# A change to a kernel

A Trainium2 kernel in Tile. Each change is traced through the code before it is run; then its result is given, and at the end why.

## The inputs

From the reference program:

~~~python
D_MODEL = 2048
BATCH = 1
SEQ = 256
DEPTH = 2
MIX_WIDTH = D_MODEL
DN_HEADS = 8
DN_HEAD_DIM = (MIX_WIDTH // 2) // DN_HEADS
DN_WIDTH = DN_HEADS * DN_HEAD_DIM
CONV_K = 4
CHUNK = 64
AT_HEAD_DIM = 64
AT_Q_HEADS = (MIX_WIDTH - DN_WIDTH) // AT_HEAD_DIM
AT_KV_HEADS = 2
AT_WIDTH = AT_Q_HEADS * AT_HEAD_DIM
AT_KV_WIDTH = AT_KV_HEADS * AT_HEAD_DIM
WINDOW = 128
ROPE_THETA = 10000.0
COL_SIZES = (3 * DN_WIDTH, DN_WIDTH, DN_HEADS, DN_HEADS, AT_WIDTH, AT_KV_WIDTH, AT_KV_WIDTH)
IN_COLS = 3 * DN_WIDTH + DN_WIDTH + 2 * DN_HEADS + AT_WIDTH + 2 * AT_KV_WIDTH
FFN_DIM = ((8 * D_MODEL + 3 * 256 - 1) // (3 * 256)) * 256
N_MOD = 6
EPS = 1e-6
kernel_name = "hybrid_deltanet_swa_sink_adaln_block"
_drawn_inputs = setup_inputs
def setup_inputs(seed: int = 0) -> dict:
    key = jax.random.key(seed)
    ks = jax.random.split(key, 20)
    f32 = jnp.float32
    nrm = lambda k, shp, s: jax.random.normal(k, shp, f32) * s
    return {
        "x": nrm(ks[0], (BATCH, SEQ, D_MODEL), 1.0),
        "c": nrm(ks[1], (BATCH, D_MODEL), 1.0),
        "ln_mix": 1.0 + nrm(ks[2], (DEPTH, D_MODEL), 0.02),
        "ln_ffn": 1.0 + nrm(ks[3], (DEPTH, D_MODEL), 0.02),
        "w_ada": nrm(ks[4], (DEPTH, D_MODEL, N_MOD * D_MODEL), D_MODEL ** -0.5),
        "b_ada": nrm(ks[5], (DEPTH, N_MOD * D_MODEL), 0.02),
        "w_in": nrm(ks[6], (DEPTH, D_MODEL, IN_COLS), D_MODEL ** -0.5),
        "dn_conv_w": nrm(ks[7], (DEPTH, CONV_K, 3 * DN_WIDTH), CONV_K ** -0.5),
        "dn_a_log": jnp.log(jax.random.uniform(ks[8], (DEPTH, DN_HEADS), f32, 1.0, 16.0)),
        "dn_dt_bias": jnp.log(jnp.expm1(jax.random.uniform(ks[9], (DEPTH, DN_HEADS), f32, 0.001, 0.1))),
        "dn_norm_w": 1.0 + nrm(ks[10], (DEPTH, DN_HEAD_DIM), 0.02),
        "attn_sinks": nrm(ks[11], (DEPTH, AT_Q_HEADS), 0.5),
        "w_out": nrm(ks[12], (DEPTH, MIX_WIDTH, D_MODEL), MIX_WIDTH ** -0.5),
        "w_gate_up": nrm(ks[13], (DEPTH, D_MODEL, 2 * FFN_DIM), D_MODEL ** -0.5),
        "w_down": nrm(ks[14], (DEPTH, FFN_DIM, D_MODEL), FFN_DIM ** -0.5),
        "ln_final": 1.0 + nrm(ks[15], (D_MODEL,), 0.02),
    }
def setup_inputs(seed=0):
    import zlib
    import numpy as np
    out = dict(_drawn_inputs(seed))
    spreads = {}
    factors = {'ln_mix': 3.748,
     'ln_ffn': 3.098,
     'dn_norm_w': 6.136,
     'attn_sinks': 42.515,
     'ln_final': 7.824}
    for name, (base, spread) in spreads.items():
        noise = np.random.default_rng([zlib.crc32(name.encode()), seed]).standard_normal(out[name].shape)
        drawn = base * np.exp(spread * noise) if base else spread * noise
        out[name] = __import__('jax').numpy.asarray(drawn.astype(out[name].dtype))
    for name, factor in factors.items():
        out[name] = (out[name] * factor).astype(out[name].dtype)
    return out
~~~

## The kernel

This version passes the check below. Parts that the changes do not touch are left out, as marked.

~~~python
import numpy as np
import concourse.bass as bass
import concourse.tile as tile
from concourse import mybir
F32 = mybir.dt.float32
F32R = mybir.dt.float32r
AF = mybir.ActivationFunctionType
ALU = mybir.AluOpType
PSUM = bass.MemoryType.PSUM
D, T, L, H, NH, FT = 2048, 256, 2, 8, 16, 44
KT = D // 128
NF, NB = 22, 2
EPS = 1e-6
NACT, NMID = 30, 8
NEG = -1e30
AHEAD, BATCH = 2, 4
JOBS = [("ak", 0), ("av", 0)] + [("aq", h) for h in range(AHEAD)]
for _h in range(BATCH):
    JOBS += [("k", _h), ("q", _h)] + [("aq", AHEAD + _h // 2)] * (_h % 2)
for _h in range(H):
    JOBS += [("v", _h), ("z", _h)]
    for _n in range(BATCH, H):
        if _n - BATCH == _h:
            JOBS += [("k", _n), ("q", _n), ("aq", _n)]
EARLY = [(kind, h) for kind, h in JOBS if kind in ("ak", "av", "aq", "k", "q") or (kind == "v" and h < 2)]
TILES = EARLY + [job for job in JOBS if job not in EARLY]
GROUPS = ((0, 2), (2, 4), (4, 6), (6, 10), (10, 16))
FIRST = 10
COLS = (1, 0, 2, 4)
ROWS = [(0, m) for m in (2, 4, 3, 5) if m not in COLS] + [(1, m) for m in (1, 0, 2, 4, 3, 5)]
class Cols:
    def __init__(self):
        self.n, self.at = 0, {}
    def add(self, name, n):
        self.at[name] = (self.n, n)
        self.n += n
CONST = Cols()
for _n, _w in (
    ("ident", 128), ("triX", 256), ("sel", 8), ("ls", 128), ("amask", 256), ("cos", 256), ("sin", 256),
    ("own", 128), ("id16", 16), ("bm", 8), ("m16", 8),
):
    CONST.add(_n, _w)
PAR = Cols()
PAR.add("ln_final", 16)
for _l in range(L):
    for _n, _w in (("ln_mix", 16), ("ln_ffn", 16), ("conv", 96), ("norm_w", 1), ("sink", 16), ("a_log", 8), ("dt", 8)):
        PAR.add(f"{_n}{_l}", _w)
def constants():
    p = np.arange(128)[:, None]
    j = np.arange(128)[None, :]
    out = {"sel": p % 32 == np.arange(8)[None, :], "ident": p == j, "triX": np.concatenate([j >= p, np.ones((128, 128))], 1), "ls": p > j}
    own = np.where(j <= p, 0.0, NEG)
    out["amask"] = np.concatenate([np.where(j > p, 0.0, NEG), own], 1)
    inv = 10000.0 ** (-np.arange(32, dtype=np.float32) * np.float32(2.0) / np.float32(64))
    ang = np.arange(T, dtype=np.float32)[None, :] * inv.astype(np.float32)[np.arange(128) % 32][:, None]
    out["cos"] = np.cos(ang.astype(np.float64))
    out["sin"] = np.sin(ang.astype(np.float64)) * np.where(p % 64 < 32, -1.0, 1.0)
    b16 = p // 16 == np.arange(128)[None, :] // 16
    out["own"], out["bm"] = -1.0 * (b16 & (p < j)), b16[:, ::16]
    out["id16"] = p % 16 == np.arange(16)[None, :]
    n = np.arange(8)[None, :] % 4
    out["m16"] = -1.0 * ((p // 32 == n) & (p // 16 % 2 == 1))
    return np.concatenate([np.asarray(out[k], np.float32) for k in CONST.at], 1)
P_, D_, A_, G_, N_ = "tensor", "vector", "scalar", "gpsimd", None
class Timed:
    PRICE = {"vector": (95, 1.07), "scalar": (125, 0.83), "gpsimd": (120, 2.3)}
    def __init__(self, nc):
        self.nc, self.floor, self.end, self.count = nc, 0, 0, 0
        self.form = None
        self.clock = {e: 0 for e in ("tensor", "vector", "scalar", "gpsimd")}
        for e in self.clock:
            setattr(self, e, Engine(self, e))
        self.loads = 0
    def dma(self, out, in_, after=0):
        n = 4
        for d in out.shape:
            n *= d
        self.loads = max(self.loads, self.clock["tensor"], after) + n / 350
        self.nc.sync.dma_start(out=out, in_=in_)
        return self.loads + 2000
    def carry(self, out, in_):
        self.nc.sync.dma_start(out=out, in_=in_)
        self.count += 1
        self.end = max(self.end, self.floor)
    def price(self, e, op, a, k):
# ... lines 86 to 100 left out
        t = first + rest * n
        for name in ("scalar", "scalar1", "scalar2", "bias", "scale"):
            if not isinstance(k.get(name, 0.0), (int, float, type(None))):
                t += 65
# ... lines 105 to 109 left out
    def charge(self, e, op, a, k):
        t = max(self.clock[e], self.floor) + self.price(e, op, a, k)
        self.clock[e] = t
        self.end = max(self.end, t)
        self.count += 1
class Engine:
    def __init__(self, timed, name):
        self.timed, self.name, self.real = timed, name, getattr(timed.nc, name)
    def __getattr__(self, op):
        f = getattr(self.real, op)
        def call(*a, **k):
            self.timed.charge(self.name, op, a, k)
            return f(*a, **k)
        return call
class Held:
    def __init__(self, ap, drop):
        self.ap, self.drop = ap, drop
JOIN = 4, 2
HEADS = {"pm": 3, "psm": 5}, {"w3": 5, "B": 6, "z": 3, "dn": 2, "ry": 2}
FFN = {"pr": 2, "psm": 4}, {"mid": NMID}
START = HEADS[0], {"ry": 1, "wx": 8}
STAGE_TOO = {"ak", "vT", "U", "W", "V", "dy", "av", "junk", "yn", "qi", "ui", "uc", "mc", "hi", "y16", "wy"}
class Build:
    def __init__(self, nc, sb, tc):
        self.nc, self.sb, self.tc = nc, sb, tc
        self.k = self.stage = 0
        self.st = self.ps = None
        self.tiles = self.banks = {}
        self.free = {"act": NACT, "cv": 4, "do": 2, "th": 2, "kq": 3, "n2": 6}
        self.free["head"] = 2
        self.total = dict(self.free)
    def lay(self, stage):
        banks, tiles = stage or ({}, {})
        same = banks is self.banks
        for tag in list(self.tiles) + list(self.banks) * (not same):
            assert self.free.pop(tag) == self.total.pop(tag), tag
        for pool in (self.st, self.ps)[: 1 if same else 2]:
            if pool is not None:
                pool.__exit__(None, None, None)
        self.tiles, self.mine = tiles, set(tiles) | STAGE_TOO
        self.free.update(tiles)
        self.total.update(tiles)
        if stage:
            self.st = self.tc.tile_pool(name=f"st{self.stage}", bufs=1)
            self.stp = self.st.__enter__()
        if not same:
            self.banks = banks
            self.free.update(banks)
            self.total.update(banks)
            if stage:
                self.ps = self.tc.tile_pool(name=f"ps{self.stage}", bufs=1, space=PSUM)
                self.pool = self.ps.__enter__()
        self.stage += 1
    def take(self, tag, phase, n=1):
        while self.free[tag] < n:
            yield N_
        self.free[tag] -= n
        yield phase
    def give(self, tag, n=1):
        self.free[tag] += n
        assert self.free[tag] <= self.total[tag], tag
    def t(self, tag, shape, dt=F32, bufs=None):
        self.k += 1
        pool = self.stp if tag in self.mine else self.sb
        return pool.tile(shape, dt, tag=tag, name=f"{tag}_{self.k}", bufs=self.total.get(tag, bufs))
    def bank(self, tag="psm"):
        self.k += 1
        n = 1024 if tag == "pr" else 512
        return self.pool.tile([128, n], F32, tag=tag, name=f"{tag}_{self.k}", bufs=self.total[tag])
class Steps:
    HOP, SLACK = 300, 600
    def __init__(self, nc):
        self.nc, self.live, self.pump, self.idle = nc, [], lambda: None, lambda: None
    def add(self, gen, rank=1, phase=N_):
        self.live.append([gen, phase, self.now() + self.HOP, rank])
    def start(self, gen, rank):
        nc = self.nc
        nc.floor, nc.end = self.now(), 0
        phase = next(gen)
        self.live.append([gen, phase, nc.end + self.HOP, rank])
        nc.floor = 0
    def now(self):
        return self.nc.clock["tensor"]
    def room(self, engine, slack=SLACK):
        return self.nc.clock[engine] <= self.now() + slack
# ... lines 195 to 210 left out
    def tick(self):
        self.run((P_, N_))
        self.pump()
        self.run((D_, A_, G_, N_))
        self.idle()
    def wait(self):
        n = self.nc.count
        self.tick()
        if self.nc.count == n:
            self.nc.clock["tensor"] += 100
            self.stuck += 1
            assert self.stuck < 10000
        else:
            self.stuck = 0
    stuck = 0
    def grab(self, b, tag):
        while not b.free[tag]:
            self.wait()
        b.free[tag] -= 1
    def drain(self):
        while self.live:
            self.wait()
class Weights:
    AHEAD, SPLIT, BUFS = 6, 5, 4
    def __init__(self, b):
        self.b, self.nc = b, b.nc
        self.units, self.parts, self.marks = [], [], {}
        self.loaded = self.nsplit = self.p = 0
        self.tiles, self.freed, self.ready, self.cur = {}, {}, {}, []
        self.tags = {}
    def add(self, src, n):
        u = len(self.units)
        self.units.append((src, n))
        self.parts += [(u, lo, min(n, lo + 4)) for lo in range(0, n, 4)]
    def mark(self, name):
        self.marks[name] = len(self.units)
    def tile(self, src):
        for u in range(2):
            self.add(src[:, u * 1024 : u * 1024 + 1024], 8)
    def across(self, src, lo, hi):
        self.add(src[:, :, lo * 128 : hi * 128].rearrange("i p c -> p i c"), src.shape[0] * (hi - lo))
    def quad(self, pairs):
        for lo in range(0, KT, 4):
            for src in pairs:
                self.across(src, lo, lo + 4)
    def unit(self):
        return self.parts[min(self.p, len(self.parts) - 1)][0]
    def tag(self, u):
        return "wy" if u < self.marks["mix0"] and u % 2 else "w"
    def room(self):
        u = self.loaded
        return sum(self.tag(v) == self.tag(u) for v in self.tiles) < self.BUFS
    def load(self, upto):
        while self.loaded < min(upto, len(self.units)) and self.room():
            u = self.loaded
            src, n = self.units[u]
            tag = self.tag(u)
            before = self.tags.setdefault(tag, [])
            before.append(u)
            w = self.b.t(tag, [128, 1024], bufs=self.BUFS)
            to = w[:, : n * 128]
            if len(src.shape) == 3:
                to = to.rearrange("p (i c) -> p i c", i=src.shape[1])
            freed = self.freed.get(before[-1 - self.BUFS], 0) if len(before) > self.BUFS else 0
            self.tiles[u] = (w, self.nc.dma(to, src, freed))
            self.loaded += 1
    def split(self, upto, force=True):
        nc, b = self.nc, self.b
        while self.nsplit < min(upto, len(self.parts)):
# ... lines 280 to 306 left out
    def here(self):
        u = self.unit()
        return (
            self.cur or self.p in self.ready or (u < self.loaded and self.tiles[u][1] <= self.nc.clock["tensor"])
        )
    def part(self):
        self.split(self.p + 1)
        self.p += 1
        return self.ready.pop(self.p - 1)
    def block(self):
        if not self.cur:
            self.cur = self.part()
        return self.cur.pop(0)
def trunk(tc, xT, bada, c, c_col, par, con, w_in, w_ba, w_ada0, w_ada, w_out, w_gu, w_dn, out):
    nc = Timed(tc.nc)
    with (
        tc.tile_pool(name="sb", bufs=1) as sb,
        tc.manual_schedule(),
    ):
        b = Build(nc, sb, tc)
        b.lay(START)
        S = Steps(nc)
        pr = b.t("par", [128, PAR.n])
        cn = b.t("con", [128, CONST.n])
        x = b.t("x", [128, KT, T])
        cs = b.t("cs", [128, D])
        cc = b.t("cc", [128, KT])
        mod = b.t("mod", [128, L, 96])
        def wide(a):
            return CONST.at[a][0]
        nc.dma(cc, c_col)
        nc.gpsimd.memset(cs[:, 0 : KT * 32 + 32], 0.0)
        nc.dma(mod, bada)
        nc.dma(pr, par)
        nc.dma(cn[:, : wide("ls")], con[:, : wide("ls")])
        x_at = [nc.dma(x[:, lo : lo + 4, :], xT[:, lo : lo + 4, :]) for lo in range(0, KT, 4)]
        def P(name, lo=0, hi=None):
            a, n = PAR.at[name]
            return pr[:, a + lo : a + (n if hi is None else hi)]
        def C(name):
            a, n = CONST.at[name]
            return cn[:, a : a + n]
        ident, triX, ls = C("ident"), C("triX"), C("ls")
        tri, ones = triX[:, 0:128], triX[:, 128:256]
        one = ones[:, 0:1]
        half_c = b.t("halfc", [128, 2, 2])
        nc.vector.memset(half_c[:, 0, :], 0.5)
        nc.vector.memset(half_c[:, 1, :], -0.5)
        W = Weights(b)
        for l in range(L):
            if l == 0:
                for lo, hi in GROUPS[:-1]:
                    n = 8 // (hi - lo)
                    for i in range(0, len(EARLY), n):
                        W.across(w_in[0, i : i + n], lo, hi)
            W.mark(f"mix{l}")
            if l > 0:
                W.quad([w_in[l, 0:2], w_in[l, 2:4]])
            for job in JOBS[4:] if l else JOBS:
# ... lines 366 to 368 left out
                else:
                    W.tile(src)
# ... lines 371 to 375 left out
            for nb in range(NB):
                for f in range(2 if nb == 0 else 0, NF):
                    for g in range(2):
                        W.tile(w_gu[l, nb * NF + f, g])
# ... lines 380 to 385 left out
        class Ada:
            BUFS = 3
            def __init__(self):
                self.todo = [(0, m, j, i) for j in range(8) for m in (1, 0) for i in range(4)]
                self.first = len(self.todo)
                self.todo += [(0, m, j, i) for m in COLS[2:] for j in range(8) for i in range(4)]
                self.cols = len(self.todo)
                self.todo += [(l, m, k, i) for l, m in ROWS for k in range(KT) for i in range(2)]
                self.last = {it[:2]: n + 1 for n, it in enumerate(self.todo)}
                self.nload = self.nstart = self.ndone = self.force = 0
                self.tiles, self.sums, self.freed, self.have = {}, {}, {}, set()
                self.busy, self.groups, self.ready = [False, False], 0, False
                self.due = [(64, W.marks["mix0"])] + [
                    (n, W.marks[at] - 6)
                    for n, at in (
                        (135, "out0"), (162, "ffn0"), (192, "down0"), (345, "mix1"), (345, "out1"), (352, "ffn1"), (384, "down1")
                    )
                ]
                self.quiet = [W.marks[at] for at in ("ffn0", "mix1", "ffn1", "end")]
            def want(self, u):
                lo_n, lo_u = self.due[0]
                for n, uu in self.due[1:]:
                    if u < uu:
                        return lo_n + int((n - lo_n) * max(0, u - lo_u) / (uu - lo_u) + 0.999)
                    lo_n, lo_u = n, uu
                return lo_n
            def room(self):
                n = self.nload - self.ndone
                return n < (b.total["wx"] if self.nload < self.first else self.BUFS)
            def load(self):
                l, m, k, i = self.todo[self.nload]
                early = self.nload < self.first
                w = b.t("wx" if early else "wada", [128, 1024], bufs=self.BUFS)
                n = self.nload - (b.total["wx"] if early else self.BUFS)
                if self.nload < self.cols:
                    src = w_ada0[COLS.index(m), k, i]
                else:
                    src = w_ada[ROWS.index((l, m)), k][:, i * 1024 : i * 1024 + 1024]
                self.tiles[self.nload] = (w, nc.dma(w, src, self.freed.get(n, 0)))
                self.nload += 1
# ... lines 426 to 473 left out
            def finish(self, m, j, size, to, half):
# ... lines 475 to 492 left out
                self.have.update((0, m, k) for k in range(2 * j, 2 * (j + size)))
            def rows(self, n):
                l, m, k, i = self.todo[n]
                w, _ = self.tiles.pop(n)
# ... lines 497 to 518 left out
            def through(self, l, m):
                self.force = self.last[l, m]
                while not all((l, m, k) in self.have for k in range(KT)):
                    S.wait()
            def loads(self, u):
                n = min(max(self.want(u + 3), self.force), len(self.todo))
                while self.nload < n and self.room():
                    self.load()
            def step(self):
                u = W.unit()
                hush = any(at - 3 <= u <= at for at in self.quiet)
                while self.ready and self.nstart < self.nload and self.tiles[self.nstart][1] <= S.now():
# ... lines 531 to 537 left out
                    self.nstart += 1
                    S.start(self.rows(n), 1)
        ada = Ada()
        first, na, nw = [], 0, 0
        for n, upto in zip([0] + [len(EARLY) * (hi - lo) // 8 for lo, hi in GROUPS[:-1]], [hi for _, hi in GROUPS]):
            m = upto * 4 - na
            both = [((i + 1) / m, 0, na + i + 1) for i in range(m)] + [((i + 0.5) / n, 1, nw + i + 1) for i in range(n)]
            first += [e[1:] for e in sorted(both)]
            na, nw = na + m, nw + n
        first.insert(40, (2, 0))
        w_of = {}
        def load_ba(l):
            b.free["kq"] -= 1
            w_of[l] = b.t("kq", [128, KT, 32])
            nc.dma(w_of[l], w_ba[l])
        def pump():
            while first:
                kind, n = first[0]
                if kind == 0 and ada.room():
                    ada.load()
                elif kind == 1 and W.room():
                    W.load(n)
                elif kind == 2 and b.free["kq"]:
                    load_ba(0)
                    nc.dma(cn[:, wide("ls") :], con[:, wide("ls") :])
                else:
                    break
                first.pop(0)
            u = W.unit()
            if not first:
                W.load(u + W.AHEAD + 1)
                ada.loads(u)
            W.split(W.p + W.SPLIT, force=False)
        def M(l, m, lo=0, hi=16):
            return mod[:, l, m * 16 + lo : m * 16 + hi]
        def mm3(q, w, a, first, last):
            wh, wl, nc.floor = w
            nc.tensor.matmul(q, wh, a[:, 0, :], start=first, stop=False)
            nc.tensor.matmul(q, wh, a[:, 1, :], start=False, stop=False)
            nc.tensor.matmul(q, wl, a[:, 0, :], start=False, stop=last)
            nc.floor = 0
        def mm2(q, w, a, first, last):
            wh, wl, nc.floor = w
            nc.tensor.matmul(q, wh, a.rearrange("p a c -> p (a c)"), start=first, stop=False)
            nc.tensor.matmul(q[:, 0:T], wl, a[:, 0, :], start=False, stop=last)
            nc.floor = 0
        def into(q, mm, acts, lo, hi):
            for k in range(lo, hi):
                S.tick()
                while acts[k] is None or not W.here():
                    S.wait()
                mm(q, W.block(), acts[k], k == lo, k == hi - 1)
        def gemm(acts, lo=0, hi=None, tag="pm"):
            S.grab(b, tag)
            q = b.bank(tag)[:, 0:T]
            into(q, mm3, acts, lo, len(acts) if hi is None else hi)
            return Held(q, lambda: b.give(tag))
        def gemm_two(acts, lo=0, hi=None, tag="pm"):
            S.grab(b, tag)
            q = b.bank(tag)
            into(q, mm2, acts, lo, len(acts) if hi is None else hi)
            return Held(q, lambda: b.give(tag))
        def gemm_pair(acts):
            S.grab(b, "pr")
            q = b.bank("pr")
            for i in range(2):
                into(q[:, i * 512 : i * 512 + 512], mm2, acts, 0, KT)
            return Held(q, lambda: b.give("pr"))
        def quad(mm, qs, make):
            for k, a in enumerate(make()):
                if k % 4 == 0:
                    ws = [W.part() for _ in range(4)]
                for i in range(4):
                    mm(qs[i], ws[i][k % 4], a, k == 0, k == KT - 1)
                W.load(W.unit() + W.AHEAD + 1)
                W.split(W.p + 1 + k % 4)
        def gemm_quad(make):
            tags = ("pm", "pm", "psm", "psm")
            for tag in tags:
                S.grab(b, tag)
            qs = [Held(b.bank(tag)[:, 0:T], lambda tag=tag: b.give(tag)) for tag in tags]
            quad(mm3, [q.ap for q in qs], make)
            return qs
        def pair_quad(make):
            for _ in range(2):
                S.grab(b, "pr")
            qs = [Held(b.bank("pr"), lambda: b.give("pr")) for _ in range(2)]
            quad(mm2, [q.ap[:, i * 512 : i * 512 + 512] for q in qs for i in range(2)], make)
            return qs
        def act_tile(tag="act"):
            return b.t(tag, [128, 2, T], F32R)
        def split_act(src, outs, at, tag="act"):
            yield from b.take(tag, A_)
            a = act_tile(tag)
            nc.scalar.copy(out=a[:, 0, :], in_=src)
            yield D_
            nc.vector.tensor_tensor(out=a[:, 1, :], in0=src, in1=a[:, 0, :].bitcast(F32), op=ALU.subtract)
            outs[at] = a
        def power(out, in_, which):
            nc.gpsimd.tensor_tensor(out=out, in0=in_, in1=half_c[:, which, :], op=ALU.pow)
# ... lines 638 to 657 left out
        def rms(key):
            S.grab(b, "psm")
            q = b.bank()
            for tb in range(2):
                for i, s in enumerate(sums[key]):
                    nc.tensor.matmul(
                        q[:, tb : tb + 1], s[:, tb * 128 : (tb + 1) * 128], one, start=i == 0, stop=i == 1
                    )
            b.give("th")
            b.give("psm")
            return rms_row([q[:, 0:2]])
# ... lines 669 to 696 left out
                def scaled(k):
                    y = b.t("cv", [128, T])
                    nc.vector.scalar_tensor_tensor(
                        out=y, in0=x[:, k, :], scalar=g[:, k : k + 1], in1=rb.ap, op0=ALU.mult, op1=ALU.mult
                    )
                    ys.append(y)
# ... lines 703 to 781 left out
        def partial(i):
            if i // 2 not in slots:
                assert b.free["act"]
                b.free["act"] -= 1
                slots[i // 2] = [b.t("act", [128, 2, T]), 2]
            return slots[i // 2][0][:, i % 2, :]
        def drop_partial(i):
            slots[i // 2][1] -= 1
            if not slots[i // 2][1]:
                del slots[i // 2]
                b.give("act")
        def keep(q, i, begin):
            to = partial(i)
            eng = D_ if not begin or nc.clock["vector"] < nc.clock["scalar"] else A_
            yield eng
            if not begin:
                nc.vector.tensor_tensor(out=to, in0=q.ap, in1=to, op=ALU.add)
            elif eng == A_:
                nc.scalar.copy(out=to, in_=q.ap)
            else:
                nc.vector.tensor_copy(out=to, in_=q.ap)
            q.drop()
        def added(q, i, then):
            to = partial(i)
            yield D_
            nc.vector.tensor_tensor(out=to, in0=q.ap, in1=to, op=ALU.add)
            q.drop()
            yield from then(Held(to, lambda: drop_partial(i)))
        def betas(l, hs, got):
# ... lines 811 to 839 left out
            beta = b.t("beta", [128, 2, 8], bufs=2)
            nc.scalar.activation(out=beta, in_=ba[:, :, 0:8], func=AF.Tanh, scale=0.5)
            na = b.t("nega", [128, 8], bufs=1)
            nc.scalar.activation(out=na, in_=P(f"a_log{l}"), func=AF.Exp)
            v, u, s, s2, y = (b.t(n, [128, 2, 8], bufs=1) for n in ("sp_v", "sp_u", "sp_s", "sp_s2", "sp_y"))
            yield D_
# ... lines 846 to 848 left out
            yield A_
            nc.scalar.activation(out=u, in_=u, func=AF.Exp, scale=-1.0)
            yield D_
            nc.vector.tensor_scalar(out=beta, in0=beta, scalar1=0.5, scalar2=0.5, op0=ALU.mult, op1=ALU.add)
            nc.vector.tensor_scalar(out=na, in0=na, scalar1=-1.0, scalar2=None, op0=ALU.mult)
            yield D_
            nc.vector.tensor_scalar(out=s, in0=u, scalar1=2.0, scalar2=None, op0=ALU.add)
            nc.vector.reciprocal(out=s, in_=s)
            nc.vector.tensor_tensor(out=s, in0=s, in1=u, op=ALU.mult)
            nc.vector.tensor_tensor(out=s2, in0=s, in1=s, op=ALU.mult)
            nc.vector.tensor_scalar(out=y, in0=s2, scalar1=2.0 / 15, scalar2=2.0 / 13, op0=ALU.mult, op1=ALU.add)
            for n in (11, 9, 7, 5, 3, 1):
                nc.vector.tensor_tensor(out=y, in0=y, in1=s2, op=ALU.mult)
                nc.vector.tensor_scalar(out=y, in0=y, scalar1=2.0 / n, scalar2=None, op0=ALU.add)
                if n in (9, 5):
                    yield D_
            nc.vector.tensor_tensor(out=y, in0=y, in1=s, op=ALU.mult)
            g = b.t("g", [128, 2, 8], bufs=2)
            nc.vector.scalar_tensor_tensor(out=g, in0=v, scalar=0.0, in1=y, op0=ALU.max, op1=ALU.add)
            for tb in range(2):
                nc.vector.tensor_tensor(out=g[:, tb, :], in0=g[:, tb, :], in1=na, op=ALU.mult)
            got += [beta, g]
        def rope(q, res):
            yield from b.take("cv", N_)
            yield from b.take("ry", A_)
            xs = b.t("cv", [128, T])
            y = b.t("ry", [128, T])
            for i in range(4):
                nc.scalar.copy(out=xs[i * 32 : i * 32 + 32, :], in_=q.ap[(i ^ 1) * 32 : (i ^ 1) * 32 + 32, :])
                if i == 1:
                    yield A_
            yield D_
            nc.vector.tensor_tensor(out=y, in0=q.ap, in1=C("cos"), op=ALU.mult)
            q.drop()
            yield G_
            nc.gpsimd.tensor_tensor(out=xs, in0=xs, in1=C("sin"), op=ALU.mult)
            yield D_
            nc.vector.tensor_tensor(out=y, in0=y, in1=xs, op=ALU.add)
            b.give("cv")
            res.append(y)
        def kv_heads(l, kvq, got):
            while len(kvq) < 2:
                yield N_
            qk, qv = kvq
            yield from b.take("cv", A_)
            vT = b.t("cv", [128, T])
            nc.scalar.copy(out=vT, in_=qv.ap)
            qv.drop()
            res = []
            yield from rope(qk, res)
            k = res[0]
            yield from b.take("psm", P_)
            v = b.t("av", [128, 2, 128], bufs=1)
            q = b.bank()
            for tb in range(2):
                nc.tensor.transpose(q[:, tb * 128 : tb * 128 + 128], vT[:, tb * 128 : tb * 128 + 128], ident)
            b.give("cv")
            yield A_
            kks = []
            for n in range(2):
                kk = b.t("ak", [128, T], bufs=2)
                for hh in range(2):
                    nc.scalar.copy(out=kk[hh * 64 : hh * 64 + 64, :], in_=k[n * 64 : n * 64 + 64, :])
                kks.append(kk)
            b.give("ry")
            yield D_
            nc.vector.tensor_copy(out=v.rearrange("p a c -> p (a c)"), in_=q[:, 0:256])
            b.give("psm")
            ns = b.t("nsink", [128, 16], bufs=2)
            nc.vector.tensor_scalar(out=ns, in0=P(f"sink{l}"), scalar1=-1.0, scalar2=None, op0=ALU.mult)
            got += kks + [v, ns]
        SPANS = ((0, 0, 128), (1, 128, 384))
        def attention(l, j, q, kv, outs):
            while len(kv) < 4:
                yield N_
            res = []
            yield from rope(q, res)
            while j and outs[j - 1] is None:
                yield N_
            yield from b.take("psm", P_, 2)
            q = res[0]
            kk, v, ns = kv[j // 4], kv[2], kv[3]
            vh = v[:, :, (j // 4) * 64 : (j // 4) * 64 + 64]
            ss, sms = [b.bank() for _ in range(2)], []
            for lo, hi, k0, k1 in ((0, 128, 0, 128), (128, 384, 0, 256)):
                for hh in range(2):
                    at = slice(hh * 64, hh * 64 + 64)
                    c0 = min(lo, 128)
                    nc.tensor.matmul(ss[hh][:, lo:hi], q[at, c0 : c0 + 128], kk[at, k0:k1], start=True, stop=True)
            b.give("ry")
            for hh in range(2):
                yield from b.take("w3", D_)
                h, s = 2 * j + hh, ss[hh]
                sm = b.t("w3", [128, 384])
                mx = b.t("amx", [128, 2], bufs=2)
                for tb, lo, hi in SPANS:
                    ma = C("amask")[:, 128:256] if tb == 0 else C("amask")
                    nc.vector.tensor_tensor_reduce(
                        out=sm[:, lo:hi], in0=s[:, lo:hi], in1=ma, scale=1.0, scalar=-3e38,
                        op0=ALU.add, op1=ALU.max, accum_out=mx[:, tb : tb + 1],
                    )
# ... lines 950 to 999 left out
        def twice_silu(out, y):
            yield from b.take("th", A_)
            th = b.t("th", [128, T])
            nc.scalar.activation(out=th, in_=y, func=AF.Tanh, scale=0.5)
            yield D_
            nc.vector.scalar_tensor_tensor(out=out, in0=th, scalar=1.0, in1=y, op0=ALU.add, op1=ALU.mult)
            b.give("th")
        def conv_silu(l, out, q, ct, st, name):
            cw = P(f"conv{l}", ct * 4, ct * 4 + 4)
            yield from b.take("cv", A_)
            y = b.t("cv", [128, T])
            nc.scalar.activation(out=y, in_=q.ap, func=AF.Copy, scale=cw[:, 3:4])
            for d in (1, 2, 3):
                yield D_
# ... lines 1014 to 1018 left out
            yield from twice_silu(out, y)
            b.give("cv")
            st[name] = out
        def gate(q, st):
            yield from b.take("z", N_)
            z = b.t("z", [128, T])
            yield from twice_silu(z, q.ap)
            q.drop()
            st["z"] = z
        def pairs(ap, s):
            return ap.rearrange("p (m two b) -> p m two b", two=2, b=s)
        def scores(l, h, st, bt):
            while len(st["bg"]) < 2:
                yield N_
            beta, g = st["bg"]
            yield from b.take("w3", G_)
            gt = b.t("w3", [128, 384])
            nc.gpsimd.tensor_tensor(out=gt[:, 0:256], in0=triX, in1=g[:, 0, h : h + 1].to_broadcast([128, 256]), op=ALU.mult)
            nc.gpsimd.tensor_tensor(out=gt[:, 256:384], in0=tri, in1=g[:, 1, h : h + 1].to_broadcast([128, 128]), op=ALU.mult)
            yield from b.take("psm", P_)
            qe = b.bank()
            nc.tensor.matmul(qe[:, 0:256], ls, gt[:, 0:256], start=True, stop=False)
            nc.tensor.matmul(qe[:, 128:256], ones, gt[:, 256:384], start=False, stop=True)
            nc.tensor.matmul(qe[:, 256:384], ls, gt[:, 256:384], start=True, stop=True)
            b.give("w3")
            yield from b.take("w3", A_)
            E = b.t("w3", [128, 384])
            nc.scalar.activation(out=E, in_=qe[:, 0:384], func=AF.Exp)
            b.give("psm")
            yield G_
            ed = E.rearrange("p (a c) -> p a c", c=128)
            for i in (0, 2):
                nc.gpsimd.affine_select(
                    out=ed[:, i, :], in_=ed[:, i, :], pattern=[[1, 128]], compare_op=ALU.is_ge, fill=0.0,
                    base=0, channel_multiplier=-1,
                )
            while "q" not in st or "k" not in st:
                yield N_
            yield from b.take("B", N_)
            yield from b.take("cv", A_)
            kq = st["kq"]
            sq = b.t("cv", [128, T])
            nc.scalar.activation(out=sq, in_=kq[:, 1, :], func=AF.Square)
            yield from b.take("psm", P_, 2)
            g1, g2 = b.bank(), b.bank()
            kqf = kq.rearrange("p a c -> p (a c)")
            nc.tensor.matmul(g1, kq[:, 0, 0:128], kqf, start=True, stop=True)
            nc.tensor.matmul(g2[:, 0:256], kq[:, 0, 128:256], kq[:, :, 128:256], start=True, stop=True)
            for tb in range(2):
                nc.tensor.matmul(g2[:, 256 + tb : 257 + tb], sq[:, tb * 128 : tb * 128 + 128], one, start=True, stop=True)
            b.give("kq")
            b.give("cv")
            yield D_
            sk = b.t("sk", [128, 2], bufs=2)
            junk = b.t("junk", [128, 128], bufs=2)
            for tb, src in ((0, g1[:, 0:128]), (1, g2[:, 0:128])):
                nc.vector.tensor_tensor_reduce(
                    out=junk, in0=src, in1=ident, scale=1.0, scalar=4 * EPS, op0=ALU.mult, op1=ALU.add,
                    accum_out=sk[:, tb : tb + 1],
                )
            sc = b.t("sc", [128, 2], bufs=2)
            nc.vector.reciprocal(out=sc, in_=sk)
            nc.vector.tensor_tensor(out=sc, in0=sc, in1=beta[:, :, h], op=ALU.mult)
            B = b.t("B", [128, 2, 384])
            nc.vector.scalar_tensor_tensor(
# ... lines 1084 to 1113 left out
            if bt["n"] == BATCH:
                S.add(inverses(bt, bt["ui"]), 0)
        def inverses(bt, ui):
            yield A_
            qi = b.t("qi", [64, 272], bufs=1)
# ... lines 1119 to 1125 left out
            nc.vector.tensor_copy(out=ui[:, 1:256:34], in_=qi[:, 1:256:34])
            def parts(of, n):
                t = 8 // n
                v = of.rearrange("p (t r) -> p t r", t=t)[:, :, 0 : 2 * n * 16].rearrange("p t (i c) -> p t i c", c=16)
                return lambda i, j: v[:, :, i * n : i * n + n, j * n : j * n + n]
# ... lines 1131 to 1166 left out
        def delta(l, h, st, bt, y16, outs):
# ... lines 1168 to 1171 left out
            MT = B[:, 0, :]
            MT3 = MT.rearrange("p (a c) -> p a c", a=3)
            U = b.t("U", [128, 256], bufs=2)
# ... lines 1175 to 1275 left out
            V = b.t("V", [128, 2, 128], bufs=2)
# ... lines 1277 to 1301 left out
            I = B[:, 1, :]
# ... lines 1303 to 1343 left out
        def swiglu(q, mids, f):
# ... lines 1345 to 1352 left out
            sg = b.t("th", [128, T])
            nc.scalar.activation(out=sg, in_=gu[:, 0, :], func=AF.Silu)
            yield D_
            md = gu[:, 1, :]
# ... lines 1357 to 1365 left out
        th = b.t("th", [128, KT])
        nc.scalar.activation(out=th, in_=cc, func=AF.Tanh, scale=0.5)
        nc.vector.tensor_scalar(out=th, in0=th, scalar1=0.5, scalar2=0.5, op0=ALU.mult, op1=ALU.add)
        nc.vector.tensor_tensor(out=cs[:, 31 : KT * 32 : 32], in0=th, in1=cc, op=ALU.mult)
        S.pump, S.idle = pump, ada.step
        hs = [None] * KT
        S.grab(b, "psm")
        S.add(ada.products(), 0)
        S.add(first_normed(x_at, P("ln_mix0"), hs), 0)
        for g, (lo, hi) in enumerate(GROUPS[:-1]):
            for i in range(len(EARLY)):
                S.add(keep(gemm(hs, lo, hi, "pm" if i % 8 < 3 else "psm"), i, g == 0))
        while None in hs or ada.ndone < ada.first or first:
            S.wait()
        b.lay(HEADS)
        for l in range(L):
            kvq, kv, bgs = [], [], []
            four = {}
            if l > 0:
                load_ba(l)
                hs, make = normed(f"m{l}", P(f"ln_mix{l}"), l, 0, 1)
                four = dict(zip(JOBS, gemm_quad(make)))
            def project(kind, h, then, rank=1):
                if (kind, h) in four:
                    S.add(then(four[kind, h]), rank)
                elif l == 0 and (kind, h) in EARLY:
                    i = TILES.index((kind, h))
                    S.add(added(gemm(hs, *GROUPS[-1]), i, then), rank)
                else:
                    S.add(then(gemm(hs)), rank)
            def put(q):
                kvq.append(q)
                yield from ()
            outs = [None] * KT
            y16s = [b.t("y16", [128, 256], bufs=2) for _ in range(2)]
            for y16 in y16s:
                nc.gpsimd.memset(y16, 0.0)
            ui = b.t("ui", [64, 272], bufs=1)
            nc.gpsimd.memset(ui, 0.0)
            nc.gpsimd.memset(ui[:, 0:256:17], 1.0)
            sts, bts = {}, [{"ui": ui} for _ in range(H // BATCH)]
            for kind, h in JOBS:
                if kind in ("ak", "av"):
# ... lines 1409 to 1468 left out
def kernel(**inputs):
# ... lines 1470 to 1473 left out
    def col(v):
        return v.reshape(-1, 128).T
    def row(v):
        return np.broadcast_to(v[None, :], (128, v.size))
# ... lines 1478 to 1514 left out
    args = [nc.dram_tensor(n, v.shape, mybir.dt.from_np(v.dtype), kind="ExternalInput").ap() for n, v in ins.items()]
    args.append(nc.dram_tensor("out", (128, KT, T), F32, kind="ExternalOutput").ap())
# ... lines 1517 to 1522 left out
~~~

## The check

Each version is built for the chip and then run in the instruction-level simulator with its race detector on. The run must end, and the outputs must be finite and agree with the reference within bounds. A version can fail by a data race, a semaphore race, a deadlock, NaN or inf, wrong values, a read of memory that it has not written, or a refusal by the build. The simulator fills memory that was never written with NaN and refuses most reads of bytes that still belong to an earlier tile. Tile gives a tile its slot at its first write; tiles of one tag take their slots in the order in which the code first writes them, while other ready work may be reordered; a deadlock over slots is found when the kernel is built.

## Change 1, to the kernel above

~~~diff
--- before.py
+++ after.py
@@ -36,8 +36,8 @@
         self.n += n
 CONST = Cols()
 for _n, _w in (
-    ("ident", 128), ("triX", 256), ("sel", 8), ("ls", 128), ("amask", 256), ("cos", 256), ("sin", 256),
-    ("own", 128), ("id16", 16), ("bm", 8), ("m16", 8),
+    ("ident", 128), ("triX", 256), ("sel", 8), ("amask", 256), ("cos", 256), ("sin", 256),
+    ("own", 128), ("id16", 16), ("bm", 8), ("m16", 8), ("rows", 6), ("of", 8),
 ):
     CONST.add(_n, _w)
 PAR = Cols()
@@ -48,7 +48,7 @@
 def constants():
     p = np.arange(128)[:, None]
     j = np.arange(128)[None, :]
-    out = {"sel": p % 32 == np.arange(8)[None, :], "ident": p == j, "triX": np.concatenate([j >= p, np.ones((128, 128))], 1), "ls": p > j}
+    out = {"sel": p % 32 == np.arange(8)[None, :], "ident": p == j, "triX": np.concatenate([j >= p, np.ones((128, 128))], 1)}
     own = np.where(j <= p, 0.0, NEG)
     out["amask"] = np.concatenate([np.where(j > p, 0.0, NEG), own], 1)
     inv = 10000.0 ** (-np.arange(32, dtype=np.float32) * np.float32(2.0) / np.float32(64))
@@ -60,6 +60,9 @@
     out["id16"] = p % 16 == np.arange(16)[None, :]
     n = np.arange(8)[None, :] % 4
     out["m16"] = -1.0 * ((p // 32 == n) & (p // 16 % 2 == 1))
+    r = [p % 4 == i for i in range(4)]
+    out["rows"] = np.concatenate([r[0], r[2], r[1] | r[3], -1.0 * r[1], -1.0 * r[3], r[0] | r[2]], 1)
+    out["of"] = p // 4 == np.arange(8)[None, :]
     return np.concatenate([np.asarray(out[k], np.float32) for k in CONST.at], 1)
 P_, D_, A_, G_, N_ = "tensor", "vector", "scalar", "gpsimd", None
 class Timed:
@@ -125,10 +128,10 @@
     def __init__(self, ap, drop):
         self.ap, self.drop = ap, drop
 JOIN = 4, 2
-HEADS = {"pm": 3, "psm": 5}, {"w3": 5, "B": 6, "z": 3, "dn": 2, "ry": 2}
+HEADS = {"pm": 3, "psm": 5}, {"w3": 4, "B": 5, "z": 3, "dn": 2, "ry": 2}
 FFN = {"pr": 2, "psm": 4}, {"mid": NMID}
 START = HEADS[0], {"ry": 1, "wx": 8}
-STAGE_TOO = {"ak", "vT", "U", "W", "V", "dy", "av", "junk", "yn", "qi", "ui", "uc", "mc", "hi", "y16", "wy"}
+STAGE_TOO = {"ak", "vT", "U", "W", "V", "dy", "av", "junk", "yn", "qi", "ui", "uc", "mc", "hi", "y16", "wy", "up", "down", "dh", "g4"}
 class Build:
     def __init__(self, nc, sb, tc):
         self.nc, self.sb, self.tc = nc, sb, tc
@@ -338,7 +341,7 @@
         nc.gpsimd.memset(cs[:, 0 : KT * 32 + 32], 0.0)
         nc.dma(mod, bada)
         nc.dma(pr, par)
-        nc.dma(cn[:, : wide("ls")], con[:, : wide("ls")])
+        nc.dma(cn[:, : wide("amask")], con[:, : wide("amask")])
         x_at = [nc.dma(x[:, lo : lo + 4, :], xT[:, lo : lo + 4, :]) for lo in range(0, KT, 4)]
         def P(name, lo=0, hi=None):
             a, n = PAR.at[name]
@@ -346,9 +349,11 @@
         def C(name):
             a, n = CONST.at[name]
             return cn[:, a : a + n]
-        ident, triX, ls = C("ident"), C("triX"), C("ls")
+        ident, triX = C("ident"), C("triX")
         tri, ones = triX[:, 0:128], triX[:, 128:256]
         one = ones[:, 0:1]
+        rounded = b.t("rounded", [128, 2, 128], F32R)
+        identr, later = rounded[:, 0, :], rounded[:, 1, :]
         half_c = b.t("halfc", [128, 2, 2])
         nc.vector.memset(half_c[:, 0, :], 0.5)
         nc.vector.memset(half_c[:, 1, :], -0.5)
@@ -559,7 +564,7 @@
                     W.load(n)
                 elif kind == 2 and b.free["kq"]:
                     load_ba(0)
-                    nc.dma(cn[:, wide("ls") :], con[:, wide("ls") :])
+                    nc.dma(cn[:, wide("amask") :], con[:, wide("amask") :])
                 else:
                     break
                 first.pop(0)
@@ -865,9 +870,42 @@
             nc.vector.tensor_tensor(out=y, in0=y, in1=s, op=ALU.mult)
             g = b.t("g", [128, 2, 8], bufs=2)
             nc.vector.scalar_tensor_tensor(out=g, in0=v, scalar=0.0, in1=y, op0=ALU.max, op1=ALU.add)
+            g4 = b.t("g4", [128, 2, 8, 4], bufs=1)
             for tb in range(2):
-                nc.vector.tensor_tensor(out=g[:, tb, :], in0=g[:, tb, :], in1=na, op=ALU.mult)
-            got += [beta, g]
+                nc.vector.tensor_tensor(
+                    out=g4[:, tb], in0=g[:, tb, :].unsqueeze(2).to_broadcast([128, 8, 4]),
+                    in1=na.unsqueeze(2).to_broadcast([128, 8, 4]), op=ALU.mult,
+                )
+            yield from b.take("psm", P_)
+            q = b.bank()[0:32, 0:384]
+            g0, g1 = (g4[:, tb].rearrange("p h j -> p (h j)") for tb in range(2))
+            nc.tensor.matmul(q[:, 0:256], g0, triX, start=True, stop=False)
+            nc.tensor.matmul(q[:, 128:256], g1, tri, start=False, stop=True)
+            nc.tensor.matmul(q[:, 256:384], g1, tri, start=True, stop=True)
+            yield from b.take("w3", A_)
+            yield from b.take("w3", A_)
+            hi, lo = (b.t("w3", [128, 384])[0:32, :] for _ in range(2))
+            hr = hi.bitcast(F32R)
+            nc.scalar.copy(out=hr, in_=q)
+            yield D_
+            nc.vector.tensor_tensor(out=lo, in0=q, in1=hi, op=ALU.subtract)
+            b.give("psm")
+            up, down = b.t("up", [32, 384], F32R, bufs=1), b.t("down", [32, 2, 128], bufs=1)
+            m = C("rows")[0:32, :]
+            ends = [t.rearrange("p (a c) -> p a c", a=3)[:, 0:3:2, :] for t in (hi, lo)]
+            nc.vector.tensor_scalar(
+                out=down, in0=ends[1], scalar1=m[:, 4:5], scalar2=m[:, 5:6], op0=ALU.mult, op1=ALU.add
+            )
+            nc.vector.scalar_tensor_tensor(
+                out=down, in0=ends[0], scalar=m[:, 3:4], in1=down, op0=ALU.mult, op1=ALU.add
+            )
+            yield D_
+            nc.vector.tensor_scalar(
+                out=lo, in0=lo, scalar1=m[:, 1:2], scalar2=m[:, 2:3], op0=ALU.mult, op1=ALU.add
+            )
+            nc.vector.scalar_tensor_tensor(out=up, in0=hi, scalar=m[:, 0:1], in1=lo, op0=ALU.mult, op1=ALU.add)
+            b.give("w3", 2)
+            got += [beta, up, down]
         def rope(q, res):
             yield from b.take("cv", N_)
             yield from b.take("ry", A_)
@@ -918,6 +956,10 @@
             nc.vector.tensor_scalar(out=ns, in0=P(f"sink{l}"), scalar1=-1.0, scalar2=None, op0=ALU.mult)
             got += kks + [v, ns]
         SPANS = ((0, 0, 128), (1, 128, 384))
+        def round_constants():
+            yield A_
+            nc.scalar.copy(out=identr, in_=ident)
+            nc.scalar.copy(out=later, in_=C("amask")[:, 128:256])
         def attention(l, j, q, kv, outs):
             while len(kv) < 4:
                 yield N_
@@ -1028,30 +1070,22 @@
         def pairs(ap, s):
             return ap.rearrange("p (m two b) -> p m two b", two=2, b=s)
         def scores(l, h, st, bt):
-            while len(st["bg"]) < 2:
+            while len(st["bg"]) < 3:
                 yield N_
-            beta, g = st["bg"]
-            yield from b.take("w3", G_)
-            gt = b.t("w3", [128, 384])
-            nc.gpsimd.tensor_tensor(out=gt[:, 0:256], in0=triX, in1=g[:, 0, h : h + 1].to_broadcast([128, 256]), op=ALU.mult)
-            nc.gpsimd.tensor_tensor(out=gt[:, 256:384], in0=tri, in1=g[:, 1, h : h + 1].to_broadcast([128, 128]), op=ALU.mult)
+            beta, up, down = st["bg"]
+            yield A_
+            dh = b.t("dh", [32, 2, 128], F32R, bufs=1)
+            nc.scalar.activation(out=dh, in_=down, func=AF.Copy, scale=C("of")[0:32, h : h + 1])
             yield from b.take("psm", P_)
             qe = b.bank()
-            nc.tensor.matmul(qe[:, 0:256], ls, gt[:, 0:256], start=True, stop=False)
-            nc.tensor.matmul(qe[:, 128:256], ones, gt[:, 256:384], start=False, stop=True)
-            nc.tensor.matmul(qe[:, 256:384], ls, gt[:, 256:384], start=True, stop=True)
-            b.give("w3")
+            nc.tensor.matmul(qe[:, 0:256], dh[:, 0, :], up[:, 0:256], start=True, stop=False)
+            nc.tensor.matmul(qe[:, 0:128], later, identr, start=False, stop=True)
+            nc.tensor.matmul(qe[:, 256:384], dh[:, 1, :], up[:, 256:384], start=True, stop=False)
+            nc.tensor.matmul(qe[:, 256:384], later, identr, start=False, stop=True)
             yield from b.take("w3", A_)
             E = b.t("w3", [128, 384])
             nc.scalar.activation(out=E, in_=qe[:, 0:384], func=AF.Exp)
             b.give("psm")
-            yield G_
-            ed = E.rearrange("p (a c) -> p a c", c=128)
-            for i in (0, 2):
-                nc.gpsimd.affine_select(
-                    out=ed[:, i, :], in_=ed[:, i, :], pattern=[[1, 128]], compare_op=ALU.is_ge, fill=0.0,
-                    base=0, channel_multiplier=-1,
-                )
             while "q" not in st or "k" not in st:
                 yield N_
             yield from b.take("B", N_)
@@ -1378,6 +1412,7 @@
         while None in hs or ada.ndone < ada.first or first:
             S.wait()
         b.lay(HEADS)
+        S.add(round_constants(), 0)
         for l in range(L):
             kvq, kv, bgs = [], [], []
             four = {}
~~~

### Trace

1. Hunks, in order.
- CONST drops `ls` (128) and adds `rows` (6) and `of` (8). `constants()` builds them.
- HEADS: `w3` 5 to 4, `B` 6 to 5. `STAGE_TOO` gains `up`, `down`, `dh`, `g4`.
- The two constant DMAs split at `wide("amask")`.
- New tile `rounded` [128,2,128] F32R gives views `identr`, `later`.
- `betas`: `g4` [128,2,8,4], one `psm` bank, two `w3`, tiles `up` [32,384] and `down` [32,2,128]; `got` has three entries.
- `round_constants` is new and is added after `b.lay(HEADS)`.
- `scores`: `dh` [32,2,128], four F32R matmuls; the gpsimd products and `affine_select` go.

2. Constants. Is anything read before its DMA? `wide("amask")` = 128+256+8 = 392, the same split as the old `wide("ls")`. The second DMA is issued by item `(2, 0)` of `first`; the main loop waits `while ... or first`, and only then is `round_constants` added. `ident`, `amask`, `rows` and `of` are all loaded by then.

3. Prefix sums in `betas`. Row 4h+r of `q` is head h for r = 0..3. Columns 0:128 give G0[i]. Columns 128:256 give G0total from `ones`, plus G1[i] from the second matmul with start=False. Columns 256:384 give G1[i]. PSUM bits: matmul 1 clears the bank and sets 0:256; matmul 2 adds on 128:256; matmul 3 clears again but nothing accumulates afterwards. The Trainium skill's PSUM page says that only bits are cleared, so 0:256 keeps its data.

4. Row masks. `rows` columns are r0, r2, r1|r3, -r1, -r3, r0|r2. `lo` becomes r2*lo + (r1|r3); `up` = r0*hi + that, so its four rows are hi, 1, lo, 1. `down` = -r3*lo + (r0|r2), then -r1*hi is added: 1, -hi, 1, -lo. `ends` picks blocks 0 and 2, i.e. G0[j] and G1[j]. `down` reads `ends[1]` before `lo` is overwritten in place, in program order on one engine, and the in-place chain is tracked by Tile. The product over four rows is hi[i]-hi[j]+lo[i]-lo[j] = G[i]-G[j]. For 128:256 it is G0total+G1[i]-G0[j], as `ls`/`ones` gave before.

5. Head selection. `of` is p//4 == n; `C("of")[0:32, h:h+1]` keeps partitions 4h..4h+3. For h=0 that is 0..3, h=3 gives 12..15, h=7 gives 28..31. The zero rows of `dh` contribute 0 times a finite value.

6. Mask. `later[p,j]` is 0 for j<=p, else -1e30. With `identr` moving, out[m,n] = later[n,m], zero for m<=n. The old select kept column - partition >= 0, the same set. Elsewhere Exp sees about -1e30 and gives 0, finite. Blocks 0 and 2 get it, block 1 does not, as before. Bits: matmul 1 sets 0:256, matmul 2 adds on 0:128, matmul 3 clears and overwrites 256:384, matmul 4 adds there. No group is reopened after the clear.

7. Precision. Does subtracting two prefixes lose too much? `hi` is F32R-rounded and `lo` carries the remainder, so G keeps close to fp32. With G in the low thousands the absolute error is around 1e-4 to 1e-3 in the exponent. That is larger than the direct sum, but small in the decay. The check's bound is not printed.

8. Operands. F32R outputs come from ScalarE `copy`/`activation` and VectorE; the unchanged `split_act` also writes F32R from both. `dh` and `up` are both F32R; `g4` and `triX` are both fp32. VectorE ops with a PSUM input have just one (`q`). All 32-partition operands start at partition 0, so quadrants agree. The K=32 matmul uses the first row group and the next one uses all rows, including that group; they are one PE queue and overlap in rows, not disjoint row tiles. gpsimd never touches PSUM.

9. Who writes `rounded`? `round_constants` has rank 0 and needs one A_ phase. `scores` must first wait for `len(st["bg"]) < 3`, which takes `betas` many phases. The copies are emitted first, and Tile orders the reads.

10. Tokens. `betas` takes `psm` 1 and `w3` 2, gives `psm` and `w3` 2. `scores` no longer takes the `gt` slot and its give is gone too. So the assertion in `lay` closes.

11. Deadlock through `w3`/`B`? Heads 0..3 hold four B until inverses and deltas run; head 4 takes the fifth. Heads 5, 6, 7 may hold E while waiting for B: three `w3`. One remains for attention. B is freed by deltas, whose printed lines take no `w3`; `delta` is partly left out. During `betas` no E exists, since `scores` waits on its result; `betas` needs two of four while attention jobs past rope go one at a time (`outs[j - 1] is None`). No closed cycle appears in printed lines.

12. `dh` has bufs=1 and no token. `scores` writes it on ScalarE, then does `yield from b.take("psm", P_)`, then the matmuls. Could head h+1 write `dh` before head h's matmuls are emitted? If two heads are waiting for `bg`, yes: order ACT dh0, ACT dh1, PE mm0, PE mm1. dh1 then waits for mm0 and mm1. mm0 depends on dh0 and a bank, neither behind dh1, so this pair alone has no cycle. A cycle needs mm0, or a PE instruction placed ahead of it, to wait for an ACT instruction placed behind dh1, which asks for mm0 to be held up for several ticks, for instance on `psm`. When `scores` is added and how `run` orders are left out; successive heads are separated by at least two gemms. This stays open as the chief risk.

13. `up` and `down`, bufs=1, are written once per layer, in the stage pool laid for HEADS. `g4` likewise. The unseen part of `delta` may unpack `bg`; no printed line shows it.

14. Space, HEADS stage. Freed: 1536 (`w3`) + 3072 (`B`) + 456 (`con`) = 5064. Added: 1024 (`rounded`) + 1536 + 1024 + 1024 + 256 = 4864. The net is 200 bytes less. The START and FFN stages grow by 568 bytes; their totals cannot be formed.

15. Weighing. The algebra, mask, accumulation bits, tokens and load order all close. The riskiest new access is the single-slot `dh` rewrite across heads; mm0's inputs, `dh` of its own head and a bank, close the simple overlap, and what remains possible is a slot cycle, most likely under `psm` shortage. The forecast is a pass, with deadlock as the main alternative.

Verdict before the run: it passes the check (chance of passing: 68 in 100).

### Result

The version passed the check.

## Why change 1 passed

A near version produced NaN or inf:

~~~text
NonfiniteError: dt.float32@psm_590_2676_set:[[512, 128], [1, 384]]_acted has 11988 nonfinite elements, 24.3896484375%
~~~

From that version to this one:

~~~diff
--- before.py
+++ after.py
@@ -353,4 +353,6 @@
         tri, ones = triX[:, 0:128], triX[:, 128:256]
         one = ones[:, 0:1]
+        rounded = b.t("rounded", [128, 2, 128], F32R)
+        identr, later = rounded[:, 0, :], rounded[:, 1, :]
         half_c = b.t("halfc", [128, 2, 2])
         nc.vector.memset(half_c[:, 0, :], 0.5)
@@ -955,4 +957,8 @@
             got += kks + [v, ns]
         SPANS = ((0, 0, 128), (1, 128, 384))
+        def round_constants():
+            yield A_
+            nc.scalar.copy(out=identr, in_=ident)
+            nc.scalar.copy(out=later, in_=C("amask")[:, 128:256])
         def attention(l, j, q, kv, outs):
             while len(kv) < 4:
@@ -1069,21 +1075,16 @@
             beta, up, down = st["bg"]
             yield A_
-            dh = b.t("dh", [32, 2, 128], F32R, bufs=2)
+            dh = b.t("dh", [32, 2, 128], F32R, bufs=1)
             nc.scalar.activation(out=dh, in_=down, func=AF.Copy, scale=C("of")[0:32, h : h + 1])
             yield from b.take("psm", P_)
             qe = b.bank()
-            nc.tensor.matmul(qe[:, 0:256], dh[:, 0, :], up[:, 0:256], start=True, stop=True)
-            nc.tensor.matmul(qe[:, 256:384], dh[:, 1, :], up[:, 256:384], start=True, stop=True)
+            nc.tensor.matmul(qe[:, 0:256], dh[:, 0, :], up[:, 0:256], start=True, stop=False)
+            nc.tensor.matmul(qe[:, 0:128], later, identr, start=False, stop=True)
+            nc.tensor.matmul(qe[:, 256:384], dh[:, 1, :], up[:, 256:384], start=True, stop=False)
+            nc.tensor.matmul(qe[:, 256:384], later, identr, start=False, stop=True)
             yield from b.take("w3", A_)
             E = b.t("w3", [128, 384])
             nc.scalar.activation(out=E, in_=qe[:, 0:384], func=AF.Exp)
             b.give("psm")
-            yield G_
-            ed = E.rearrange("p (a c) -> p a c", c=128)
-            for i in (0, 2):
-                nc.gpsimd.affine_select(
-                    out=ed[:, i, :], in_=ed[:, i, :], pattern=[[1, 128]], compare_op=ALU.is_ge, fill=0.0,
-                    base=0, channel_multiplier=-1,
-                )
             while "q" not in st or "k" not in st:
                 yield N_
@@ -1412,4 +1413,5 @@
             S.wait()
         b.lay(HEADS)
+        S.add(round_constants(), 0)
         for l in range(L):
             kvq, kv, bgs = [], [], []
~~~

`scores` now forms the decay exponent as a difference of prefix sums, G[i]-G[j], with `dh` times `up`. In the old kernel `ls` times the `tri` products gave an empty sum, exactly 0, wherever the column lies below the partition in blocks 0 and 2. The difference does not: `na` is negative, so G falls and G[i]-G[j] is positive there, and `Exp` can overflow.

The near version computed the same `dh` and `up` (its `dh` had two slots, which does not change the values) but had no mask in PSUM. It applied `affine_select` to `E` after `Exp`. Its message names the activation output of a `psm` bank with 384 columns, which is likely `E` from `qe[:, 0:384]`. 11988 of 49152 elements were nonfinite; the two triangles together hold 16256, so the count fits inside them. The select would have filled those places, but the check meets the inf first.

The passing version adds -1e30 before `Exp` through `nc.tensor.matmul(qe[:, 0:128], later, identr, start=False, stop=True)` and its twin on 256:384. out[m,n] is later[n,m], 0 for m<=n and -1e30 otherwise, so `Exp` gives 0. Each add lands where the preceding start=True matmul set the bits, the rule of the Trainium skill's PSUM page. The rule that inf on the way fails comes from the check and the message.

The trace in hindsight. The forecast was right. Step 6 decided it: it worked out the mask's sign, orientation and blocks, and the has_written bits of all four matmuls. It noted that `Exp` gives a finite 0 in the masked places, but it did not say what the mask prevents, namely a positive exponent that overflows. One statement in step 12 is false: `dh1` waits for `mm0` alone, the reader of the slot's earlier tile. `mm1` reads `dh1` and so waits for it; had `dh1` waited for `mm1` too, that would itself be a cycle. The step's conclusion that this pair alone has no cycle holds. The byte sum in step 14 recounts to 5064 freed and 4864 added. Step 7's "low thousands" and its error size were guesses. Steps 11, 12 and 13 leaned on left-out parts of `delta`, `scores` and `run`. The pass settles for the simulator the open doubt over the single `dh` slot, the `w3` and `B` cuts, the space and the precision against the check's bound. It settles nothing about a chip run, which is not run.

To carry over. When a masked sum is rewritten as a difference of prefix sums that feeds `Exp`, check the sign of the difference in the part later discarded, and that the mask is added before `Exp`, not selected after it.
